# A change to a kernel

A Trainium2 kernel in raw Bass. Each change is traced through the code before it is run; then its result is given, and at the end why.

## The inputs

From the reference program:

~~~python
D_MODEL = 1024
BATCH = 1
SEQ = 512
DEPTH = 2
N_EVEN = (DEPTH + 1) // 2
N_ODD = DEPTH // 2
MIX_WIDTH = D_MODEL
EPS = 1e-6
HG_DIM = 128
HG_WIDTH = MIX_WIDTH // 2
HG_HEADS = HG_WIDTH // HG_DIM
DA_HEAD_DIM = 64
DA_V_DIM = 2 * DA_HEAD_DIM
DA_WIDTH = MIX_WIDTH - HG_WIDTH
DA_HEADS = DA_WIDTH // DA_V_DIM
DA_QK_WIDTH = DA_HEADS * 2 * DA_HEAD_DIM
Q_BLOCK = 128
GLA_HEADS = 4
GLA_DK = MIX_WIDTH // 2 // GLA_HEADS
GLA_DV = MIX_WIDTH // GLA_HEADS
GLA_GATE_RANK = 16
GLA_TAU = 16.0
CHUNK = 64
N_GROUPS = 4
EXPERTS_PER_GROUP = 4
N_EXPERTS = N_GROUPS * EXPERTS_PER_GROUP
TOP_K = 2
D_EXPERT = D_MODEL // 2
EVEN_SIZES = (HG_WIDTH, HG_WIDTH, HG_WIDTH, HG_WIDTH, DA_QK_WIDTH, DA_QK_WIDTH, DA_WIDTH)
EVEN_IN = 3584
ODD_SIZES = (GLA_HEADS * GLA_DK, GLA_HEADS * GLA_DK, GLA_HEADS * GLA_DV, MIX_WIDTH, GLA_GATE_RANK)
ODD_IN = 3088
kernel_name = 'hybrid_hgrn2_diffattn_gla_hmoe'
~~~

The reference program's inputs, by name, type and shape:

~~~text
x: float32 [1, 512, 1024]
attn_norm: float32 [2, 1024]
ffn_norm: float32 [2, 1024]
even_w_in: float32 [1, 1024, 3584]
even_w_out: float32 [1, 1024, 1024]
hg_lb_logits: float32 [1, 512]
hg_o_norm: float32 [1, 128]
da_q_norm: float32 [1, 64]
da_k_norm: float32 [1, 64]
da_lambda: float32 [1, 4, 64]
da_subln: float32 [1, 128]
odd_w_in: float32 [1, 1024, 3088]
gla_w_alpha: float32 [1, 16, 512]
gla_b_alpha: float32 [1, 512]
gla_o_norm: float32 [1, 256]
odd_w_out: float32 [1, 1024, 1024]
moe_w_group: float32 [2, 1024, 4]
moe_b_group: float32 [2, 4]
moe_w_router: float32 [2, 4, 1024, 4]
moe_b_router: float32 [2, 4, 4]
moe_w_gate: float32 [2, 16, 1024, 512]
moe_w_up: float32 [2, 16, 1024, 512]
moe_w_down: float32 [2, 16, 512, 1024]
~~~

## The kernel

This version passes the check below. Parts that the changes do not touch are left out, as marked.

~~~python
from contextlib import ExitStack
import concourse.bass as bass
from concourse import mybir
F32 = mybir.dt.float32
F32R = mybir.dt.float32r
I32 = mybir.dt.int32
U8 = mybir.dt.uint8
ALU = mybir.AluOpType
ACT = mybir.ActivationFunctionType
AX = mybir.AxisListType.X
P = 128
EPS = 1e-6
NEG = -1e30
class PsumBanks:
    def __init__(self, full, free):
        self.full, self.free = full, free
        self.count = [0] * 8
        self.last = [None] * 8
        self.uses = {}
    def plan(self, key, banks):
        s = banks[0]
        before = sorted({self.last[b] for b in banks if self.last[b] is not None})
        self.count[s] += 1
        self.uses[key] = (s, self.count[s], before)
        for b in banks:
            self.last[b] = (s, self.count[s])
    def plan_loop(self, key, banks, rounds):
        s = banks[0]
        self.uses[key] = (s, self.count[s] + 1, [])
        self.count[s] += rounds
        for b in banks:
            self.last[b] = (s, self.count[s])
    def acquire(self, pe, key):
        for s, n in self.uses[key][2]:
            pe.wait_ge(self.free[s], n)
    def acquire_in_loop(self, pe, key, i):
        s, n, _ = self.uses[key]
        pe.wait_ge(self.free[s], i + (n - 1))
    def wait_full(self, eng, key, i=0):
        s, n, _ = self.uses[key]
        eng.wait_ge(self.full[s], i + n)
    def filled(self, key):
        return self.full[self.uses[key][0]]
    def freed(self, key):
        return self.free[self.uses[key][0]]
class Chain:
    def __init__(self, eng, sem):
        self.eng, self.sem, self.n, self.i, self.per = eng, sem, 0, None, 0
    def __call__(self, ins):
        self.n += 1
        ins.then_inc(self.sem, 1)
        if self.i is None:
            self.eng.wait_ge(self.sem, self.n)
        else:
            self.eng.wait_ge(self.sem, self.i * self.per + self.n)
    def enter(self, i, per):
        self.i, self.per, self.start = i, per, self.n
    def leave(self, rounds):
        assert self.n - self.start == self.per
        self.n = self.start + self.per * rounds
        self.i = None
def build(nc, t):
    x_in = t["x"]
    B, T, D = x_in.shape
    NT = T // P
    KD = D // P
    NL = t["attn_norm"].shape[0]
    HW = t["hg_lb_logits"].shape[1]
    NH = 4
    DK = P
    DVS = (t["hg_o_norm"].shape[1], t["gla_o_norm"].shape[1])
    DA_D = t["da_q_norm"].shape[1]
    RANK = t["gla_w_alpha"].shape[1]
    NG, EPG = t["moe_w_group"].shape[2], t["moe_w_router"].shape[3]
    NE = NG * EPG
    NR = NG + NE
    DE = t["moe_w_gate"].shape[3]
    CAP = 96
    NX = (2 * T - 1) // CAP
    NB = NE + NX
    NBC = 32
    NEVER = (NE - 1) * CAP
    FULLS = T // CAP
    GC = 512
    LAM0 = 0.2
    QSCALE = float(DK) ** -0.5
    DASCALE = float(DA_D) ** -0.5
    GATE_SCALE = 1.0 / 16.0
    LEVELS = 7
    assert NG == EPG
    assert (B, NT, KD, NL, HW, DE, NH * DVS[1]) == (1, 4, 8, 2, 512, 512, D) and NB <= NBC
    EVEN = [("dv", 6), ("dq", 4), ("dk", 5), ("f", 1), ("q", 0), ("v", 2), ("g", 3)]
    ODD = [("v", 2), ("q", 0), ("k", 1), ("v2", 3), ("g", 4), ("g2", 5)]
    MIX = [EVEN, ODD]
# ... lines 95 to 135 left out
            def weighted(n):
                return [("gw", *rest[n][1:])] if rest[n][2] in ("g", "g2") else []
# ... lines 138 to 159 left out
    def norm_steps(n):
        u = [("proj", n // 2, MIX[n // 2][0][0], i) for i in range(NT)]
        halves = [("half", *k[1:]) for k in u]
        x, stat, h, hT = ([(kind, n, i) for i in range(NT)] for kind in ("x", "stat", "h", "hT"))
        own = [("split", n // 2, 0, q) for q in range(4)]
        if n == 0:
            return [stat[0], stat[1], h[0], own[0], hT[0], *own[1:], h[1], halves[0], hT[1], stat[2], h[2], u[0], hT[2], stat[3],
                    h[3], u[1], hT[3], u[2], halves[3], u[3]]
        p = [("p", n, i) for i in range(NT)]
        return [x[0], x[1], p[0], own[0], stat[0], h[0], p[1], own[1], hT[0], own[2], own[3], stat[1], halves[0], h[1],
                x[2], p[2], hT[1], stat[2], u[0], h[2], x[3], p[3], hT[2], stat[3], u[1], h[3], hT[3], u[2],
                halves[3], u[3]]
    sums = [[("x", 0), ("x", 1), ("p", 0), ("p", 1), ("x", 2), ("p", 2), ("x", 3), ("p", 3)],
            [("x", 0), ("x", 1), ("x", 2), ("p", 0), ("p", 1), ("x", 3), ("p", 2), ("p", 3)]]
    def x_count(l, kind, i):
        if kind == "wo":
            return 4 * NT * l + i + 1
        upto = sums[l][:sums[l].index((kind, i)) + 1]
        return 4 * NT * l + NT + sum(2 if k == "x" else 1 for k, _ in upto)
# ... lines 179 to 181 left out
        def next_group(s):
            g = names.index(s[2]) if s[0] == "proj" else len(names) + s[2]
            return [("split", l, g + 1, q) for q in range(4)] if g < len(names) + 1 else [()] * 4
# ... lines 185 to 191 left out
    STEPS = [with_splits(l, norm_steps(2 * l) + mixer_steps(l)) for l in range(NL)]
    NBK = [NH * dv // GC for dv in DVS]
    ctx = ExitStack()
    with ctx:
# ... lines 196 to 198 left out
        def at(name, shape, dt, offset):
            return nc.alloc_sbuf_tensor_at(name, shape, dt, offset=offset)
        def size_of(shape, dt):
            n = 1 if dt == U8 else 4
            for s in shape[1:]:
                n *= s
            return n + (-n % 64)
        def sb(name, shape, dt=F32):
            o = cursor[0]
            cursor[0] += size_of(shape, dt)
            return at(name, shape, dt, o)
        def sem(name):
            return ctx.enter_context(nc.semaphore(name))
        x = sb("x_sb", [P, NT, D])
        KB = 1024
# ... lines 214 to 217 left out
        PIECES = 6
# ... lines 219 to 222 left out
        ones = sb("ones", [P, P])
        triu = sb("tri_before", [P, P])
        negmask = sb("causal_neg", [P, P])
        iota_f = sb("iota_free", [P, P])
# ... lines 227 to 260 left out
        def ar(name, kb, shape, dt=F32):
            return at(name, shape, dt, arena + kb * KB)
# ... lines 263 to 265 left out
        Q, K, C = ar("Q", 48, [P, NH, T]), ar("K", 56, [P, NH, T]), ar("C", 64, [P, NH, T])
        keT = ar("keT", 64, [P, NT - 1, NH * P])
        G = ar("G", 72, [P, NT, D])
# ... lines 269 to 274 left out
        AT = ar("AT", 96, [P, NT, NH, P])
        S = [[ar(f"S{l}_{i}", kb, [P, NH, DVS[l]]) for i, kb in enumerate(kbs)]
             for l, kbs in enumerate(((104, 106, 108), (104, 108, 88)))]
        QE = Q[:].rearrange("p h n -> p (h n)")
        ii, jj, xx, m1_, m2_ = (at(name, [P, P], I32, arena + 104 * KB + 4 * P * n) for n, name in enumerate(
            ("iota_i", "iota_j", "iota_x", "mask_1", "mask_2")))
        lbt = at("lb_tmp", [P, 2, NH], F32, arena + 104 * KB + 4 * P * 5)
        assert arena + 112 * KB <= nc.sbuf_usable_end
        def wgtT(par):
            return G[:, par, 0:GC]
        def stag(par):
            return G[:, 2 + par, 0:GC]
        xg = ar("xg", 16, [P, D])
        xgTh, xgTl = ar("xgT_high", 20, [P, 2, KD, CAP], F32R), ar("xgT_low", 26, [P, 2, KD, CAP], F32R)
        xgT = ar("xgT", 20, [P, KD, CAP])
        whi = ar("weight_high", 64, [P, 2, KD, GC], F32R)
        yg = [at(f"yg{k}", [P, D], F32, o) for k, o in enumerate(
            [arena + (48 + 4 * k) * KB for k in range(4)] + [ring + 48 * KB, ring + 52 * KB, arena + 68 * KB, arena + 72 * KB])]
        y_last = ar("y_last", 64, [P, D])
        yb = at("yb", [P, D], F32, ring + 48 * KB)
        ex = at("ex", [P, DE], F32, ring + 52 * KB)
        act = at("act", [P, DE], F32, ring + 54 * KB)
        cursor[0] = arena + 96 * KB
        actT = at("actT", [P, DE // P, CAP], F32, cursor[0])
        actTh = sb("actT_high", [P, DE // P, CAP], F32R)
        actTl = sb("actT_low", [P, DE // P, CAP], F32R)
        ohj = sb("ohj", [P, 2 * NT, CAP])
        ohb = sb("ohb", [P, 2 * NT, NBC])
        lastT = sb("last_onehot_T", [CAP, T])
        idx = sb("idx", [CAP, NBC], I32)
        idxcol = sb("idxcol", [CAP, 1], I32)
        rt = {}
        for name, shape in dict(
            L=[NT, NR], ge=[NT * (NG + 1), NG, NG], dif=[NT * (NG + 1), NG, NG], cnt=[NT * (NG + 1), NG],
            nth=[2, NT, NG + 1, NG], gmax=[NT], eg=[NT, NG], gsum=[NT], m12=[2, NT], e2=[NT], den=[NT],
            wt=[2, NT], OH=[2, NT, NE], tok=[2, NT, NE], M=[NT + 1, NE], R=[NT + 1, NE], rk=[2, NT], nx=[NE], off=[NE],
            q=[NT, NE], j=[NT, NE], b=[NT, NE], tA=[2, NT, NE], bc=[2, NT], jc=[2, NT], jz=[2, NT], sl=[2, NT],
            w_of=[2, NT], w_last=[NT], ein=[16, NE],
            ein2=[16, NE], eidf=[16],
        ).items():
            if name == "ein":
# ... lines 316 to 319 left out
        w_places = [arena + 48 * KB, ring + 16 * KB, ring, ring + 32 * KB, arena + 32 * KB, arena]
        ew = [at(f"expert_w{j}", [P, KD, GC], F32, o) for j, o in enumerate(w_places)]
        ew_lo = [at(f"expert_w_low{j}", [P, KD, GC], F32R, o) for j, o in enumerate(w_places)]
        PS = ctx.enter_context(nc.psum_tensor("PS", [P, 8, GC], F32))
        hbuf = [nc.dram_tensor(f"h_rows{l}", (T, D), F32).ap() for l in range(NL)]
        ybuf = [nc.dram_tensor(f"y_rows{l}", (NB * CAP, D), F32).ap() for l in range(NL)]
# ... lines 326 to 339 left out
        consts = sem("consts_ready")
# ... lines 341 to 378 left out
        def stage_root(what, u):
            return NT + (NT if what == "dk" else 0) + u + 1
        def in_parts(s):
            return s[0] != "xT"
        def unit_bank(s):
            return s[3] % 2 if s[1] == 0 and s[2] in ("dk", "f", "q") else s[3]
# ... lines 385 to 445 left out
        def bank(key):
            return PS[:, bk.uses[key][0], :]
        def wide(key, dv):
            b = bk.uses[key][0]
            return PS[:, b:b + NH * dv // GC, :].rearrange("p a b -> p (a b)")
        def expert_loop(eng, body, link=None):
# ... lines 452 to 465 left out
        SPLITS = 4
        KS = KD // SPLITS
        GATE, DOWN, UP, LAST = 2, 3, 4, 3 * NE - 1
        def place(l, p0, par):
            return (p0 + 3 * par) % 6
        def wait_loaded(eng, l, p0, b, par):
            r = (p0 + 3 * par) // 6
            eng.wait_ge(ew_loaded[place(l, p0, par)], b * 8 + (16 * (8 * l + r + 1) - 8 * par))
        def high_count(l, pos, part):
            return SPLITS * (3 * NE * l + pos) + part + 1
        LOWS = 3 * SPLITS - 1
        def low_count(l, pos, part):
            done = SPLITS * (pos - 2) - (pos - 2) // 3
            return (SPLITS * (3 * NE - 2) - (NE - 1)) * l + done + part + 1
        def parts(l, p0, par, part):
            j = place(l, p0, par)
            r = slice(part * KS, (part + 1) * KS)
            return ew[j][:, r], whi[:, (p0 + par) % 2, r], ew_lo[j][:, r]
        def odd_half(a, e):
            return a.rearrange("p (m two j) -> p m two j", two=2, j=1 << (e - 1))[:, :, 1]
        def piece(g, q):
            n = 4 * g + q
            r = slice(2 * q, 2 * q + 2)
            return n, raw[g % 2][:, r], g_hi[:, n % PIECES], raw_lo[g % 2][:, r]
        def group_k(g, k):
            return g_hi[:, (4 * g + k // 2) % PIECES, k % 2], raw_lo[g % 2][:, k]
        def scaled_count(l, e, p):
            return (2 * LEVELS + 3) * l + (2 * e + p if e else 1)
        block = ctx.enter_context(nc.Block())
        @block.sync
        def _(sp):
            def load_group(n, src):
                if n - 2 in reader:
                    bk.wait_full(sp, reader[n - 2])
                sp.dma_start(raw[n % 2][:], src).then_inc(w_loaded[n % 2], 16)
            def cols(w, c):
                return w[:, c * GC:(c + 1) * GC].rearrange("(k p) n -> p k n", p=P)
            def param(dst, src, s):
                sp.dma_start(dst, src, allow_slow_non_contiguous=True).then_inc(s, 16)
            def load_heads_params():
                param(lb[:, 0:NH], t["hg_lb_logits"][0].rearrange("(h p) -> p h", p=P), par1)
                for half in range(2):
                    param(dqw[half * DA_D:(half + 1) * DA_D, :], t["da_q_norm"].rearrange("a n -> n a"), par1)
                    param(dkw[half * DA_D:(half + 1) * DA_D, :], t["da_k_norm"].rearrange("a n -> n a"), par1)
                param(lamv[:], t["da_lambda"].rearrange("a b n -> a (b n)").broadcast_to([P, 4 * DA_D]), par1)
                param(subw[:], t["da_subln"].broadcast_to([P, DVS[0]]), par1)
                param(onw[:, 0:DVS[0]], t["hg_o_norm"].broadcast_to([P, DVS[0]]), on_loaded)
            def load_router(l):
                param(rw[:, :, 0:NG], t["moe_w_group"][l].rearrange("(k p) g -> p k g", p=P), rw_loaded)
                for g in range(NG):
                    param(rw[:, :, NG + g * EPG:NG + (g + 1) * EPG],
                          t["moe_w_router"][l, g].rearrange("(k p) e -> p k e", p=P), rw_loaded)
                param(nwT[:], t["ffn_norm"][l].rearrange("(k p) -> p k", p=P), rw_loaded)
                param(rb[:, 0:NG], t["moe_b_group"][l:l + 1, :].broadcast_to([P, NG]), rw_loaded)
                param(rb[:, NG:], t["moe_b_router"][l:l + 1].rearrange("a g e -> a (g e)").broadcast_to([P, NE]),
                      rw_loaded)
            def load_late_params(l):
                n = 2 * l + 1
                sp.wait_ge(h_ready, NT * n)
                param(normw[:], t["ffn_norm"][l:l + 1, :].broadcast_to([P, D]), nw_loaded)
                load_router(l)
                if l == 0:
                    param(balpha[:], t["gla_b_alpha"][0].rearrange("(h p) -> p h", p=P), par2)
                    param(walpha[0:RANK, :], t["gla_w_alpha"][0], par2)
                    param(wa[:], t["odd_w_in"][0][:, NH * 2 * DK + 2 * D:].rearrange("(k p) n -> p k n", p=P), par2)
# ... lines 531 to 536 left out
            for l in range(NL):
# ... lines 538 to 547 left out
                def load(name, e, dst, done):
                    src = t["moe_w_" + name][l, bass.ds(e, 1)].rearrange("a (k p) n -> p (a k) n", p=P)
                    if name == "down":
                        dst = dst.rearrange("p (k c) n -> p k (c n)", c=2)
                    sp.dma_start(dst, src).then_inc(done, 16)
                def expert(name, e, p0, par=0):
                    j = place(l, p0, par)
                    load(name, e, ew[j][:], ew_loaded[j])
                def taken(name, b):
                    bk.wait_full(sp, (name, l), b)
                    sp.sem_inc(group_taken, 1)
# ... lines 559 to 571 left out
                def block_loads(b, par, before="down"):
                    taken(before, b - 1 if before == "down" else b)
                    expert("down", b + 1, DOWN + 3, par)
                    taken("up", b)
                    expert("up", b + 2, UP + 3, par)
                    if not (isinstance(b, int) and b == NE - 3):
                        taken("gate", b + 1)
                        expert("gate", b + 3, GATE + 6, par)
# ... lines 580 to 614 left out
        def _(pool):
            pool.memset(ident[:], 0.0).then_inc(consts, 1)
            pool.memset(ones[:], 1.0).then_inc(consts, 1)
            pool.memset(negmask[:], 0.0).then_inc(consts, 1)
            pool.memset(neghalf[:], -0.5).then_inc(consts, 1)
            pool.wait_ge(consts, 4)
            pool.affine_select(out=ident[:], in_=ident[:], compare_op=ALU.not_equal, fill=1.0, base=0,
                               pattern=[[-1, P]], channel_multiplier=1).then_inc(consts, 1)
            pool.affine_select(out=triu[:], in_=ones[:], compare_op=ALU.is_gt, fill=0.0, base=0,
                               pattern=[[1, P]], channel_multiplier=-1).then_inc(consts, 1)
            pool.affine_select(out=negmask[:], in_=negmask[:], compare_op=ALU.is_ge, fill=NEG, base=0,
                               pattern=[[-1, P]], channel_multiplier=1).then_inc(consts, 1)
            pool.iota(iota_f[:], [[1, P]], base=0, channel_multiplier=0,
                      allow_small_or_imprecise_dtypes=True).then_inc(consts, 1)
            pool.iota(tok_id[:], [[P, NT]], base=0, channel_multiplier=1,
                      allow_small_or_imprecise_dtypes=True).then_inc(consts, 1)
            pool.iota(ii[:], [[1, P]], base=0, channel_multiplier=0).then_inc(consts, 1)
            pool.iota(jj[:], [[0, P]], base=0, channel_multiplier=1).then_inc(consts, 1)
            pool.memset(y_last[0:CAP, :], 0.0).then_inc(zero_ready, 1)
            def store_zeros():
                pool.wait_ge(zero_ready, 1)
                for l in range(NL):
                    pool.dma_start(ybuf[l][NEVER:NEVER + CAP, :], y_last[0:CAP, :]).then_inc(zero_stored, 16)
            def gather(l, b, col, n0, done):
                pool.tensor_copy(idxcol[:], idx[:, bass.ds(b, 1)]).then_inc(col, 1)
                pool.wait_ge(col, n0)
                pool.sem_inc(gather_issued, 1)
                pool.indirect_dma_start(xg[0:CAP, :], None, hbuf[l][:], bass.IndirectOffsetOnAxis(idxcol[:], 0)
                                        ).then_inc(done, 16)
            roots = [0]
            def power(dst):
                roots[0] += 1
                pool.wait_ge(mean_ready, roots[0])
                pool.tensor_tensor(dst, dst, neghalf[:, 0:dst.shape[-1]], ALU.pow).then_inc(root_ready, 1)
            def gather_outputs(l, rows):
                for k in range(2 * NT):
                    i, c = divmod(k, 2)
                    if k == 5:
                        bk.wait_full(pool, ("actT", l), NE - 1)
                    pool.indirect_dma_start(yg[k][:], None, ybuf[l][0:rows], bass.IndirectOffsetOnAxis(
                        slot[:, c, i:i + 1], 0)).then_inc(yg_sem[k], 16)
            for l in range(NL):
# ... lines 657 to 670 left out
                def next_rows(b):
                    bk.wait_full(pool, ("xgT", l), b - 1)
                    gather(l, b, idxcol_ready, b + (l * (NE - 2) - 1), gathered)
                def up_low(b, par):
                    w, hi, lo = parts(l, UP, par, SPLITS - 1)
                    pool.wait_ge(w_hi, b * (3 * SPLITS) + high_count(l, UP, SPLITS - 1))
                    pool.tensor_tensor(lo, w, hi.bitcast(F32), ALU.subtract).then_inc(w_lo_pool, 1)
                next_rows(2)
                next_rows(3)
# ... lines 680 to 690 left out
                with pool.If(more > 0):
                    pool.wait_ge(y_stored, 16 * (NE - 1) * (l + 1))
                    pool.wait_ge(ov_idx[l], 1)
                    with pool.Fori(0, NX) as b:
                        pool.wait_ge(ov_pe[l], b * 4 + 1)
                        gather(l, b + NE, ov_col[l], b + 1, ov_gathered[l])
                    pool.wait_ge(ov_act[l], 4 * NX)
                    gather_outputs(l, NB * CAP)
                with pool.If(more < 1):
                    pool.wait_ge(y_stored, 16 * (NE - 1) * (l + 1))
                    gather_outputs(l, NE * CAP)
        @block.scalar
        def _(sc):
            link = Chain(sc, a_step)
            act_ = sc.activation
            etmp_uses = [0]
            def take_etmp():
                if etmp_uses[0]:
                    sc.wait_ge(etmp_free, etmp_uses[0])
                etmp_uses[0] += 1
            def param(dst, src, s):
                sc.dma_start(dst, src, allow_slow_non_contiguous=True).then_inc(s, 16)
            def load_norm(n):
                if n:
                    sc.wait_ge(h_ready, NT * n)
                w = t["attn_norm"] if n % 2 == 0 else t["ffn_norm"]
                param(normw[:], w[n // 2:n // 2 + 1, :].broadcast_to([P, D]), nw_loaded)
            def row_stat(n, i):
                if etmp_uses[0]:
                    sc.wait_ge(etmp_free, etmp_uses[0])
                act_(etmp[:].rearrange("p a b -> p (a b)"), x[:, i], ACT.Square,
                     accum_out=xss[:, i:i + 1]).then_inc(sq_done, 1)
                sc.wait_ge(sq_done, NT * n + i + 1)
            def head_norm(key, dv, copy=None):
                nbk = NH * dv // GC
                z = PS[:, bk.uses[key][0]:bk.uses[key][0] + nbk, :]
                bk.wait_full(sc, key)
                take_etmp()
                if copy is not None:
                    link(act_(copy.unsqueeze(1), z, ACT.Copy))
                    link(act_(etmp[:, 0:nbk], z, ACT.Square))
                    sc.sem_inc(e_ready, 1)
                    sc.sem_inc(bk.freed(key), 1)
                else:
                    act_(etmp[:, 0:nbk], z, ACT.Square).then_inc(e_ready, 1)
            load_norm(0)
            for l in range(NL):
                def high(p0, b=0, par=0, which=range(SPLITS)):
                    wait_loaded(sc, l, p0, b, par)
                    for part in which:
                        w, hi, _ = parts(l, p0, par, part)
                        act_(hi, w, ACT.Copy).then_inc(w_hi, 1)
                for s in STEPS[l]:
                    kind = s[0]
# ... lines 745 to 750 left out
                    elif kind == "split":
# ... lines 752 to 761 left out
                        if g and q >= 2:
                            sc.wait_ge(piece_done, 2 * (g - 1) + q - 1)
                        act_(hi, w, ACT.Copy).then_inc(g_hi_ready, 1)
                    elif kind == "alpha":
                        sc.wait_ge(par2, 16 * 3)
                        act_(wah[:], wa[:], ACT.Copy).then_inc(wa_ready, 1)
                    elif kind == "stat":
                        _, n, i = s
# ... lines 770 to 774 left out
                    elif kind in ("hT", "oT", "xT"):
                        i = s[2]
                        cols = slice(i * P, (i + 1) * P)
                        if in_parts(s):
                            for g in range(2):
                                bk.wait_full(sc, (*s, g))
                                act_(hTh[:, 4 * g:4 * g + 4, cols], bank((*s, g)).rearrange("p (k n) -> p k n", k=4),
                                     ACT.Copy).then_inc(hTh_ready, 1)
                        else:
                            key = (*s, 0)
# ... lines 785 to 849 left out
                    elif kind == "da":
# ... lines 851 to 862 left out
                        if i < NT * NH:
# ... lines 864 to 868 left out
                            for c in range(2):
                                link(act_(prob[:, i % 2, c, 0:n], PS[:, s0 + c, 0:n], ACT.Exp, scale=DASCALE,
                                          bias=nb[:, i % 2, c:c + 1], accum_out=sm[:, i % 2, c:c + 1]))
                            sc.sem_inc(p_ready, 1)
# ... lines 873 to 880 left out
                def rows_T(b, par):
                    key = ("xgT", l)
                    bk.wait_full(sc, key, b)
                    act_(xgTh[:, par].rearrange("p (g k) n -> p g (k n)", g=2), PS[:, 4:6, 0:4 * CAP], ACT.Copy).then_inc(xgTh_ready, 1)
                def silu(b):
                    bk.wait_full(sc, ("gate", l), b)
                    if l or not isinstance(b, int) or b:
                        sc.wait_ge(act_ready, b + l * NE)
                    link(act_(ex[0:CAP], bank(("gate", l))[0:CAP], ACT.Silu))
                    sc.sem_inc(ex_ready, 1)
                    sc.sem_inc(bk.freed(("gate", l)), 1)
                def block_act(b, par):
                    is_int = isinstance(b, int)
                    last = is_int and b == NE - 1
                    if not last:
                        bk.wait_full(sc, ("up", l), b)
                        high(DOWN, b, par)
                    key = ("actT", l)
                    bk.wait_full(sc, key, b)
                    act_(actTh[:].rearrange("p k n -> p (k n)"), bank(key)[:, 0:4 * CAP], ACT.Copy
                         ).then_inc(actTh_ready, 1)
                    if not last:
                        silu(b + 1)
                        high(UP, b, par)
                    if not (is_int and b >= NE - 2):
                        rows_T(b + 2, par)
                        bk.wait_full(sc, ("down", l), b)
                        high(GATE + 3, b, par)
                    key = ("down", l)
                    if last:
                        bk.wait_full(sc, key, b)
                        for c in range(2):
                            link(act_(y_last[0:CAP, c * GC:(c + 1) * GC], PS[0:CAP, 2 + c], ACT.Copy))
                            sc.sem_inc(y_ready, 1)
                        sc.sem_inc(bk.freed(key), 1)
                        return
                    if l or not is_int or b:
                        sc.wait_ge(y_stored, b * 16 + 16 * l * (NE - 1))
                    bk.wait_full(sc, key, b)
                    link(act_(yb[0:CAP].rearrange("p (c n) -> p c n", c=2), PS[0:CAP, 2:4], ACT.Copy))
                    sc.sem_inc(bk.freed(key), 1)
                    sc.dma_start(ybuf[l][bass.ds(b * CAP, CAP), :], yb[0:CAP, :]).then_inc(y_stored, 16)
                    if is_int and b == NE - 2:
                        high(LAST)
                rows_T(0, 0)
                silu(0)
                high(GATE, which=range(0, 2))
                rows_T(1, 1)
                high(GATE, which=range(2, SPLITS))
                key = ("lastT", l)
                bk.wait_full(sc, key)
                link(act_(lastT[:], bank(key)[0:CAP], ACT.Copy))
                sc.sem_inc(bk.freed(key), 1)
                expert_loop(sc, block_act, link)
                sc.wait_ge(eid_ready, l + 1)
                more = sc.value_load(eid[0:1, 15:16], min_val=0, max_val=NX)
                with sc.If(more > 0):
                    sc.wait_ge(y_stored, 16 * (NE - 1) * (l + 1))
                    with sc.Fori(0, NX) as b:
                        sc.wait_ge(ov_pe[l], b * 4 + 2)
                        for g in range(2):
                            ins = act_(xgT[:, 4 * g:4 * g + 4], PS[:, 4 + g, 0:4 * CAP].rearrange(
                                "p (k n) -> p k n", k=4), ACT.Copy)
                        ins.then_inc(ov_act[l], 1)
                        sc.wait_ge(ov_pe[l], b * 4 + 3)
                        act_(ex[0:CAP], PS[0:CAP, 0, :], ACT.Silu).then_inc(ov_act[l], 1)
                        sc.wait_ge(ov_pe[l], b * 4 + 4)
                        act_(actT[:].rearrange("p k n -> p (k n)"), PS[:, 6, 0:4 * CAP], ACT.Copy
                             ).then_inc(ov_act[l], 1)
                        sc.wait_ge(ov_pe[l], b * 4 + 5)
                        act_(yb[0:CAP, :].rearrange("p (c n) -> p c n", c=2), PS[0:CAP, 2:4, :], ACT.Copy
                             ).then_inc(ov_y[l], 1)
                        sc.wait_ge(ov_y[l], b + 1)
# ... lines 954 to 958 left out
        def _(pe):
            pe.wait_ge(consts, 11)
            n_st = 0
            def three(out, pairs, first, final):
                (ah, al), (bh, bl) = pairs
                pe.matmul(out, ah, bh, start=first, stop=False)
                pe.matmul(out, ah, bl, start=False, stop=False)
                return pe.matmul(out, al, bh, start=False, stop=final)
            def rows_of_last(l, i):
                key = ("P", l, i)
                if i == 0:
                    pe.wait_ge(bk.freed(("lastT", l)), bk.uses[("lastT", l)][1])
                bk.acquire(pe, key)
                for c in range(2):
                    if i == 0:
                        pe.wait_ge(y_ready, 2 * l + c + 1)
                    ins = pe.matmul(PS[:, bk.uses[key][0] + c], lastT[:, i * P:(i + 1) * P],
                                    y_last[0:CAP, c * GC:(c + 1) * GC], start=True, stop=True)
                ins.then_inc(bk.filled(key), 1)
            for l in range(NL):
# ... lines 979 to 1181 left out
                M = rt["M"]
# ... lines 1183 to 1203 left out
                def wait_low(pos, b, part):
                    if pos < 2:
                        pe.wait_ge(w_lo_first, SPLITS * (2 * l + pos) + part + 1)
                    else:
                        if pos == UP and part == SPLITS - 1:
                            pe.wait_ge(w_lo_pool, b + (l * (NE - 1) + 1))
                        else:
                            pe.wait_ge(w_lo, b * LOWS + low_count(l, pos, part))
                def rows_T(b):
                    key = ("xgT", l)
                    pe.wait_ge(gathered, b * 16 + 16 * l * (NE - 1))
                    bk.acquire_in_loop(pe, key, b)
                    for c in range(KD):
                        ins = pe.transpose(PS[:, 4 + c // 4, c % 4 * CAP:(c % 4 + 1) * CAP],
                                           xg[0:CAP, c * P:(c + 1) * P], ident[0:CAP, 0:CAP])
                    ins.then_inc(bk.filled(key), 1)
                def act_T(b):
                    key = ("actT", l)
                    pe.wait_ge(act_ready, b + (l * NE + 1))
                    bk.acquire_in_loop(pe, key, b)
                    for c in range(DE // P):
                        ins = pe.transpose(bank(key)[:, c * CAP:(c + 1) * CAP], act[0:CAP, c * P:(c + 1) * P],
                                           ident[0:CAP, 0:CAP])
                    ins.then_inc(bk.filled(key), 1)
                def into(name, b, par, p0, b0, par0, midway=None):
                    key = (name, l)
                    hi, lo = whi[:, (p0 + par0) % 2], ew_lo[place(l, p0, par0)]
                    bk.acquire_in_loop(pe, key, b)
                    for k in range(KD):
                        if k % KS == 0:
                            wait_low(p0, b0, k // KS)
                        if k == KD // 2 and midway:
                            midway()
                        ins = three(bank(key)[0:CAP], ((xgTh[:, par, k], xgTl[:, par, k]),
                                                       (hi[:, k], lo[:, k])), k == 0, k == KD - 1)
                    ins.then_inc(bk.filled(key), 1)
                def block_pe(b, par):
                    is_int = isinstance(b, int)
                    last = is_int and b == NE - 1
                    if last:
                        act_T(b)
                    else:
                        pe.wait_ge(xgT_ready, b + (l * NE + 2))
                        into("gate", b + 1, 1 - par, GATE, b, par, lambda: act_T(b))
                    if not (is_int and b >= NE - 2):
                        rows_T(b + 2)
                    p0, b0, par0 = (LAST, 0, 0) if last else (DOWN, b, par)
                    hi, lo = whi[:, (p0 + par0) % 2], ew_lo[place(l, p0, par0)]
                    pe.wait_ge(actT_ready, b + (l * NE + 1))
                    key = ("down", l)
                    bk.acquire_in_loop(pe, key, b)
                    for k in range(DE // P):
                        wait_low(p0, b0, k)
                        for c in range(2):
                            ins = three(PS[0:CAP, 2 + c], ((actTh[:, k], actTl[:, k]),
                                                           (hi[:, 2 * k + c], lo[:, 2 * k + c])),
                                        k == 0, k == DE // P - 1)
                    ins.then_inc(bk.filled(key), 1)
                    if not last:
                        into("up", b + 1, 1 - par, UP, b, par)
                pe.wait_ge(xgT_ready, l * NE + 1)
                into("gate", 0, 0, 0, 0, 0)
                into("up", 0, 0, 1, 0, 0, lambda: rows_T(1))
                key = ("lastT", l)
                pe.wait_ge(last_ready, l + 1)
                bk.acquire(pe, key)
                for i in range(NT):
                    ins = pe.transpose(bank(key)[0:CAP, i * P:(i + 1) * P], ohj[:, i], ident[:])
                ins.then_inc(bk.filled(key), 1)
                expert_loop(pe, block_pe)
                pe.wait_ge(eid_ready, l + 1)
                more = pe.value_load(eid[0:1, 15:16], min_val=0, max_val=NX)
                with pe.If(more > 0):
                    pe.wait_ge(bk.freed(("down", l)), bk.uses[("down", l)][1] + NE - 1)
                    pe.wait_ge(ov_oh[l], 4 * NT)
                    for k in range(2 * NT):
                        ins = pe.matmul(PS[0:CAP, 0, 0:NBC], ohj[:, k], ohb[:, k], start=k == 0, stop=k == 2 * NT - 1)
                    ins.then_inc(ov_pe[l], 1)
                    with pe.Fori(0, NX) as b:
                        pe.wait_ge(ov_gathered[l], b * 16 + 16)
                        for c in range(KD):
                            ins = pe.transpose(PS[:, 4 + c // 4, c % 4 * CAP:(c % 4 + 1) * CAP],
                                               xg[0:CAP, c * P:(c + 1) * P], ident[0:CAP, 0:CAP])
                        ins.then_inc(ov_pe[l], 1)
                        pe.wait_ge(ov_act[l], b * 4 + 1)
                        pe.wait_ge(ov_loaded[l], b * 48 + 48)
                        for g in range(2):
                            for k in range(KD):
                                ins = pe.matmul(PS[0:CAP, g, :], xgT[:, k], ew[g][:, k, :], start=k == 0,
                                                stop=k == KD - 1)
                        ins.then_inc(ov_pe[l], 1)
# ... lines 1295 to 1310 left out
        def _(ve):
# ... lines 1312 to 1315 left out
            def wait_e():
                e_uses[0] += 1
                ve.wait_ge(e_ready, e_uses[0])
            def rsqrt(dst, sums, n):
                roots[0] += 1
                ts(dst, sums, 1.0 / n, EPS, ALU.mult, ALU.add).then_inc(mean_ready, 1)
                ve.wait_ge(root_ready, roots[0])
# ... lines 1323 to 1339 left out
            def constants():
# ... lines 1341 to 1356 left out
                link(ts(subw[:], subw[:], 1.0 - LAM0, None, ALU.mult))
                ve.wait_ge(consts, 11)
                link(tt(xx[:], ii[:], jj[:], ALU.bitwise_xor))
                link(tt(m1_[:], ii[:], jj[:], ALU.is_gt))
# ... lines 1361 to 1369 left out
            def add_gathered(l, i):
                for c in range(2):
                    k = 2 * i + c
                    ve.wait_ge(yg_sem[k], 16 * (l + 1))
                    if c:
                        ve.wait_ge(x_new, x_count(l, "x", i) - 1)
                    stt(x[:, i], yg[k][:], rt["wt"][:, c, i:i + 1], x[:, i], ALU.mult, ALU.add).then_inc(x_new, 1)
            def add_last(l, i):
                key = ("P", l, i)
                bk.wait_full(ve, key)
                ve.wait_ge(x_new, x_count(l, "x", i))
                xs = x[:, i].rearrange("p (c n) -> p c n", c=2)
                b = bk.uses[key][0]
                link(stt(xs, PS[:, b:b + 2], rt["w_last"][:, i:i + 1], xs, ALU.mult, ALU.add))
                ve.sem_inc(x_new, 1)
                ve.sem_inc(bk.freed(key), 1)
            for l in range(NL):
                def first_low(pos, which):
                    for part in which:
                        w, hi, lo = parts(l, pos, 0, part)
                        ve.wait_ge(w_hi, high_count(l, pos, part))
                        tt(lo, w, hi.bitcast(F32), ALU.subtract).then_inc(w_lo_first, 1)
                for s in STEPS[l]:
                    kind = s[0]
# ... lines 1394 to 1430 left out
                    elif kind == "split":
                        g = first_group[l] + s[2]
                        n, w, hi, lo = piece(g, s[3])
                        ve.wait_ge(g_hi_ready, n + 1)
                        tt(lo, w, hi.bitcast(F32), ALU.subtract).then_inc(g_lo_ready, 1)
                    elif kind == "alpha":
                        ve.wait_ge(wa_ready, 1)
                        tt(wal[:], wa[:], wah[:].bitcast(F32), ALU.subtract).then_inc(wa_ready, 1)
                        ve.wait_ge(par2, 16 * 3)
                        bk.wait_full(ve, s)
# ... lines 1441 to 1548 left out
                    elif kind == "da":
# ... lines 1550 to 1564 left out
                        if 0 <= i < NT * NH:
# ... lines 1566 to 1569 left out
                            p0, p1 = (prob[:, i % 2, c, 0:n] for c in range(2))
                            stt(p0, p1, rs[:, i, 1:2], p0, ALU.mult, ALU.add).then_inc(wgt_ready, 1)
                        i -= 2
                        if i >= 0 and i % NH == NH - 1:
# ... lines 1574 to 1627 left out
                for c in range(2):
# ... lines 1629 to 1631 left out
                    ve.sem_inc(oh_ready, 1)
                def low(p0, b=0, par=0, which=range(SPLITS)):
                    for part in which:
                        w, hi, lo = parts(l, p0, par, part)
                        ve.wait_ge(w_hi, b * (3 * SPLITS) + high_count(l, p0, part))
                        tt(lo, w, hi.bitcast(F32), ALU.subtract).then_inc(w_lo, 1)
                def rows_T(b, par):
                    key = ("xgT", l)
                    ve.wait_ge(xgTh_ready, b + (l * NE + 1))
                    def halves_of(a):
                        return a.rearrange("p (g k) n -> p g (k n)", g=2)
                    link(tt(halves_of(xgTl[:, par]), PS[:, 4:6, 0:4 * CAP], halves_of(xgTh[:, par].bitcast(F32)),
                            ALU.subtract))
                    ve.sem_inc(xgT_ready, 1)
                    ve.sem_inc(bk.freed(key), 1)
                def times_up(b):
                    ve.wait_ge(ex_ready, b + (l * NE + 1))
                    if l or not isinstance(b, int) or b:
                        s_, n_, _ = bk.uses[("actT", l)]
                        ve.wait_ge(bk.full[s_], b + (n_ - 1))
                    bk.wait_full(ve, ("up", l), b)
                    link(tt(act[0:CAP], bank(("up", l))[0:CAP], ex[0:CAP], ALU.mult))
                    ve.sem_inc(act_ready, 1)
                    ve.sem_inc(bk.freed(("up", l)), 1)
                def slots():
                    for of, by in (("bc", "b"), ("jc", "j")):
                        link(tt(r["tA"], r["OH"], r[by].unsqueeze(1).broadcast_to(both), ALU.mult))
                        link(red(r[of], r["tA"], AX, ALU.add))
                    link(stt(r["jz"], r["bc"], float(NE - 1), r["jc"], ALU.not_equal, ALU.mult))
                    link(stt(r["sl"], r["bc"], float(CAP), r["jz"], ALU.mult, ALU.add))
                    link(cp(slot[:], r["sl"]))
                def further():
                    it8 = iota_f[:, 0:16].unsqueeze(2).broadcast_to([P, 16, NE])
                    off8 = r["off"].unsqueeze(1).broadcast_to([P, 16, NE])
                    nx8 = r["nx"].unsqueeze(1).broadcast_to([P, 16, NE])
                    link(tt(r["ein"], it8, off8, ALU.subtract))
                    link(tt(r["ein2"], r["ein"], nx8, ALU.is_lt))
                    link(stt(r["ein2"], r["ein"], 0.0, r["ein2"], ALU.is_ge, ALU.mult))
                    link(tt(r["ein2"], r["ein2"], iota_f[:, 0:NE].unsqueeze(1).broadcast_to([P, 16, NE]), ALU.mult))
                    link(red(r["eidf"], r["ein2"], AX, ALU.add))
                    link(red(r["eidf"][:, 15:16], r["nx"], AX, ALU.add))
                    link(cp(eid[:], r["eidf"]))
                    ve.sem_inc(eid_ready, 1)
                def block_ve(b, par):
                    is_int = isinstance(b, int)
                    last = is_int and b == NE - 1
                    if not last:
                        low(DOWN, b, par, range(SPLITS - 1))
                    key = ("actT", l)
                    ve.wait_ge(actTh_ready, b + (l * NE + 1))
                    link(tt(actTl[:].rearrange("p k n -> p (k n)"), bank(key)[:, 0:4 * CAP],
                            actTh[:].rearrange("p k n -> p (k n)").bitcast(F32), ALU.subtract))
                    ve.sem_inc(actT_ready, 1)
                    ve.sem_inc(bk.freed(key), 1)
                    if not last:
                        low(DOWN, b, par, range(SPLITS - 1, SPLITS))
                        low(UP, b, par, range(SPLITS - 1))
                    if not (is_int and b >= NE - 2):
                        rows_T(b + 2, par)
                        low(GATE + 3, b, par)
                    if is_int and b == NE - 2:
                        low(LAST, which=range(SPLITS - 1))
                    if not last:
                        times_up(b + 1)
                    if is_int and b == NE - 2:
                        low(LAST, which=range(SPLITS - 1, SPLITS))
                    if is_int and b == 0:
# ... lines 1699 to 1711 left out
                for m in range(2, FULLS + 1):
                    link(stt(r["nx"], total, float(m * CAP), r["nx"], ALU.is_gt, ALU.add))
                link(ve.tensor_tensor_scan(r["off"], ones[:, 0:NE], r["nx"], 0.0, ALU.mult, ALU.add))
                link(tt(r["off"], r["off"], r["nx"], ALU.subtract))
                rows_T(0, 0)
                key = ("idx", l)
# ... lines 1718 to 1741 left out
                with ve.If(more > 0):
                    for k in range(2 * NT):
                        c, i = divmod(k, NT)
                        ts(ohj[:, k], iota_f[:, 0:CAP], r["jc"][:, c, i:i + 1], None, ALU.is_equal).then_inc(ov_oh[l], 1)
                        ts(ohb[:, k], iota_f[:, 0:NBC], r["bc"][:, c, i:i + 1], tok_id[:, i:i + 1],
                           ALU.is_equal, ALU.mult).then_inc(ov_oh[l], 1)
                    ve.wait_ge(ov_pe[l], 1)
                    cp(idx[:], PS[0:CAP, 0, 0:NBC]).then_inc(ov_idx[l], 1)
                    with ve.Fori(0, NX) as b:
                        ve.wait_ge(ov_act[l], b * 4 + 2)
                        ve.wait_ge(ov_pe[l], b * 4 + 3)
                        tt(act[0:CAP], PS[0:CAP, 1, :], ex[0:CAP], ALU.mult).then_inc(ov_ve[l], 1)
            for kind, i in sums[NL - 1]:
                (add_gathered if kind == "x" else add_last)(NL - 1, i)
_INS = ['x', 'attn_norm', 'ffn_norm', 'even_w_in', 'even_w_out', 'hg_lb_logits', 'hg_o_norm', 'da_q_norm',
        'da_k_norm', 'da_lambda', 'da_subln', 'odd_w_in', 'gla_w_alpha', 'gla_b_alpha', 'gla_o_norm', 'odd_w_out',
        'moe_w_group', 'moe_b_group', 'moe_w_router', 'moe_b_router', 'moe_w_gate', 'moe_w_up', 'moe_w_down']
def kernel(**inputs):
# ... lines 1760 to 1765 left out
    for name in _INS:
        a = _np.ascontiguousarray(inputs[name])
        arrays[f"in_{name}"] = a
        t[name] = nc.dram_tensor(f"in_{name}", a.shape, _mybir.dt.from_np(a.dtype), kind="ExternalInput").ap()
    t["out"] = nc.dram_tensor("out_x", inputs["x"].shape, _mybir.dt.float32, kind="ExternalOutput").ap()
# ... lines 1771 to 1774 left out
~~~

## The check

Each version is built for the chip and then run in the instruction-level simulator with its race detector on. The run must end, and the outputs must be finite and agree with the reference within bounds. A version can fail by a data race, a semaphore race, a deadlock, NaN or inf, wrong values, a read of memory that it has not written, or a refusal by the build. The simulator fills memory that was never written with NaN and refuses most reads of bytes that still belong to an earlier tile. The race detector takes semaphore waits and drains, with what follows from them, as order. Queue order serves between TensorE's matmuls and transposes, except in the row-tile case below; on another engine it does not order a compute instruction's write after an earlier compute instruction's read, whatever the distance. It also counts as data races, when nothing orders them, two engines on one PSUM bank and 32-partition quadrant, reads included; two matmuls from different row tiles of one tiling mode into one bank and quadrant; and two Pool instructions in which different Q7 cores both read or both write the same 16 partitions, the cores being counted from each operand's start partition. A wait on an engine's compute instruction covers its earlier compute instructions. Most reads of SBUF or PSUM bytes last written under another tensor's name are refused, padding included.

## Change 1, to the kernel above

~~~diff
--- before.py
+++ after.py
@@ -296,8 +296,9 @@
         act = at("act", [P, DE], F32, ring + 54 * KB)
         cursor[0] = arena + 96 * KB
         actT = at("actT", [P, DE // P, CAP], F32, cursor[0])
-        actTh = sb("actT_high", [P, DE // P, CAP], F32R)
-        actTl = sb("actT_low", [P, DE // P, CAP], F32R)
+        ACT_N = DE // P * CAP
+        actTh = sb("actT_high", [P, DE // P * CAP + P - CAP], F32R)
+        actTl = sb("actT_low", [P, DE // P * CAP + P - CAP], F32R)
         ohj = sb("ohj", [P, 2 * NT, CAP])
         ohb = sb("ohb", [P, 2 * NT, NBC])
         lastT = sb("last_onehot_T", [CAP, T])
@@ -703,6 +704,8 @@
         def _(sc):
             link = Chain(sc, a_step)
             act_ = sc.activation
+            for a in (actTh, actTl):
+                act_(a[:, ACT_N:], ones[:, 0:P - CAP], ACT.Copy)
             etmp_uses = [0]
             def take_etmp():
                 if etmp_uses[0]:
@@ -897,7 +900,7 @@
                         high(DOWN, b, par)
                     key = ("actT", l)
                     bk.wait_full(sc, key, b)
-                    act_(actTh[:].rearrange("p k n -> p (k n)"), bank(key)[:, 0:4 * CAP], ACT.Copy
+                    act_(actTh[:, 0:ACT_N], bank(key)[:, 0:4 * CAP], ACT.Copy
                          ).then_inc(actTh_ready, 1)
                     if not last:
                         silu(b + 1)
@@ -1229,13 +1232,14 @@
                     key = (name, l)
                     hi, lo = whi[:, (p0 + par0) % 2], ew_lo[place(l, p0, par0)]
                     bk.acquire_in_loop(pe, key, b)
-                    for k in range(KD):
-                        if k % KS == 0:
-                            wait_low(p0, b0, k // KS)
-                        if k == KD // 2 and midway:
+                    for n, k in enumerate((*range(KD - 2), KD - 1, KD - 2)):
+                        if n % KS == 0:
+                            wait_low(p0, b0, n // KS)
+                        if n == KD // 2 and midway:
                             midway()
-                        ins = three(bank(key)[0:CAP], ((xgTh[:, par, k], xgTl[:, par, k]),
-                                                       (hi[:, k], lo[:, k])), k == 0, k == KD - 1)
+                        wide = P if k < KD - 1 else CAP
+                        rows = [a[:, par].rearrange("p k n -> p (k n)")[:, k * CAP:k * CAP + wide] for a in (xgTh, xgTl)]
+                        ins = three(bank(key)[0:wide], (rows, (hi[:, k], lo[:, k])), n == 0, n == KD - 1)
                     ins.then_inc(bk.filled(key), 1)
                 def block_pe(b, par):
                     is_int = isinstance(b, int)
@@ -1254,9 +1258,9 @@
                     bk.acquire_in_loop(pe, key, b)
                     for k in range(DE // P):
                         wait_low(p0, b0, k)
+                        rows = [a[:, k * CAP:k * CAP + P] for a in (actTh, actTl)]
                         for c in range(2):
-                            ins = three(PS[0:CAP, 2 + c], ((actTh[:, k], actTl[:, k]),
-                                                           (hi[:, 2 * k + c], lo[:, 2 * k + c])),
+                            ins = three(PS[:, 2 + c], (rows, (hi[:, 2 * k + c], lo[:, 2 * k + c])),
                                         k == 0, k == DE // P - 1)
                     ins.then_inc(bk.filled(key), 1)
                     if not last:
@@ -1679,8 +1683,7 @@
                         low(DOWN, b, par, range(SPLITS - 1))
                     key = ("actT", l)
                     ve.wait_ge(actTh_ready, b + (l * NE + 1))
-                    link(tt(actTl[:].rearrange("p k n -> p (k n)"), bank(key)[:, 0:4 * CAP],
-                            actTh[:].rearrange("p k n -> p (k n)").bitcast(F32), ALU.subtract))
+                    link(tt(actTl[:, 0:ACT_N], bank(key)[:, 0:4 * CAP], actTh[:, 0:ACT_N].bitcast(F32), ALU.subtract))
                     ve.sem_inc(actT_ready, 1)
                     ve.sem_inc(bk.freed(key), 1)
                     if not last:
~~~

### Trace

1. The hunks, in order.
- Allocation: `actTh` and `actTl` become flat `[P, 416]` F32R (4·96+32), and `ACT_N` = 384. Everything placed after them by `sb` moves up 256 bytes in all.
- Scalar prologue: two new ACTIVATE copies write `a[:, ACT_N:]` (columns 384..415) from `ones[:, 0:32]`.
- Scalar `block_act`: the `actTh` write becomes the slice 0:384.
- PE `into`: the k order becomes 0..5, 7, 6. Stationary width is 128, except 96 for k = 7. The output is `bank(key)[0:wide]`.
- PE down product: stationary slices `k*96 : k*96+128`, output `PS[:, 2 + c]` on all 128 partitions.
- Vector: the `actTl` subtract is rewritten on 0:384.

2. Sizes and placement.
`size_of` gives 416·4 = 1664 bytes, which is 26·64, so there is no padding. `actT` is placed with `at(..., cursor[0])` and does not move the cursor. `actTh` therefore sits at arena+96 KB, bytes 0..1663, and `actTl` at bytes 1664..3327 of that place. Growth is 128 bytes each. The end of this region lies in partly omitted lines, so no total can be formed.

3. The `into` slices.
`xgTh[:, par]` flattens to 8·96 = 768 columns. k = 0 reads 0..127, k = 5 reads 480..607, k = 6 reads 576..703, and k = 7 reads 672..767 at width 96. None passes 768, and the two halves under `par` are not crossed. The 32 extra columns belong to block k+1, which `rows_T` writes whole in one Copy and one subtract before `xgT_ready`. These reads are of written bytes under the same name.

4. Does the swapped order break `wait_low`?
With n = 0, 2, 4, 6 the parts waited for are 0, 1, 2, 3. Position n = 6 uses k = 7 and n = 7 uses k = 6; both lie in part 3 (KS = 2). Positions 0..5 have k = n. `midway` fires at n = 4, as before. `wait_low(p0, b0, n // KS)` closes this.

5. Accumulation with mixed widths.
n = 0 uses k = 0, width 128, with `start` on its first matmul, so the bits of all four quadrants are cleared and the output is overwritten. At n = 6 the three matmuls write partitions 0..95, three whole quadrants. At n = 7 width 128 again adds on all four. The Trainium skill's PSUM page says the zero region is the bank times the quadrants written, so no stale bit enters rows 0..95. Rows 96..127 hold sums that the readers skip: `bank(("gate", l))[0:CAP]`, `bank(("up", l))[0:CAP]`. The local name `wide` hides the outer function only inside `into`, which does not call it.

6. Does quadrant 3 of the gate, up and down banks meet another engine?
Each group still begins with `bk.acquire_in_loop(pe, key, b)`, which is counted per bank rather than per quadrant. The readers increment `bk.freed(key)` after reading. The bank numbers of the plan are in left-out lines; the printed waits go by whole bank, so nothing printed reopens here.

7. The down slices.
k = 0 reads 0..127, k = 1 96..223, k = 2 192..319, k = 3 288..415. For k = 0..2 the extra columns are the next block, written by the Copy before `actTh_ready` and by the subtract before `actT_ready`. For k = 3 columns 384..415 come only from the prologue copies. The question is whether those bytes are validly written there and still hold that write.

8. The prologue's source.
The scalar program opens with `link = Chain(sc, a_step)`, `act_ = sc.activation`, then `act_(a[:, ACT_N:], ones[:, 0:P - CAP], ACT.Copy)`. Building the `Chain` issues no instruction, so the first scalar engine instruction reads `ones`. Its writer is Pool: `pool.memset(ones[:], 1.0).then_inc(consts, 1)`. The other readers wait: PE has `pe.wait_ge(consts, 11)`, Vector has `ve.wait_ge(consts, 11)` before its use of the iota tensors, and Pool itself waits at 4. Does scalar have any wait ahead of the copy? The printed beginning of the function is unbroken, and `load_norm(0)` and every wait come later in program order. The Trainium skill's architecture overview says that engines run in parallel and synchronise only through semaphores.
So the ACTIVATE read of `ones[:, 0:32]` and the Pool memset of the same bytes are ordered by nothing, in either direction. That is a read against a write on two engines, present in both copies. If the read runs first it also meets never-written bytes; if later, the values are right but the order is still missing.

9. Do the tail bytes survive?
`AT = ar("AT", 96, [P, NT, NH, P])` covers arena+96 KB..104 KB, 2048 words per partition. The tail of `actTh` is words 384..415, which is `AT[:, 0, 3, 0:32]`. The tail of `actTl` is words 800..831, which is `AT[:, 1, 2, 32:64]`. The prologue runs once, before the layer loop, and nothing rewrites the tails later: the loop writes touch 0:384 only. The mixer code writing `AT` lies in omitted lines, so the writes are not visible. If it fills those tiles, as the allocation suggests, the k = 3 read meets bytes last written under `AT`'s name. The expert phase comes much later than step 8 in any case. The prologue copies also carry no increment of their own.

10. Remaining hunks.
The rewritten Copy and subtract cover the same 384 columns as before, each within its operand, and `bank(key)[:, 0:4 * CAP]` matches in shape. The `.bitcast(F32)` of an F32R slice keeps its 4-byte size. The activation output in F32R from fp32 input matches the existing use for `actTh`. These close.

11. Weighing.
The missing order between the Pool memset of `ones` and the scalar copies exists on every schedule and involves the scalar engine's very first instruction, so it is met first. A read of never-written bytes at the same place depends on timing. The tail overlap with `AT` is a second fault, later and resting on unseen writers. The forecast is a data race on `ones`.

Verdict before the run: it fails with a data race (chance of passing: 3 in 100).

### Result

The version failed with a data race.

~~~text
RaceCondition: Single-core race (core 0)
READ(ones_58) without proper synchronization with prior op WRITE(ones_58) which is Pool instruction #6, but this READ is only synchronized with Pool instructions through #4.
Prior Instruction I-584 :  PL Memset out=[dt.float32@ones_58_set:[[128, 128], [1, 128]]] mode=Const constant=1065353216  update:S[consts_ready]++1
Current Instruction I-1042 : ACT Activation out=[dt.float32r@actT_high_146_set+384:[[416, 128], [1, 32]]] in=[dt.float32@ones_58_set:[[128, 128], [1, 32]], 0, 1, 0] func=ActivationFunctionType.Copy 
~~~

## Trying a fix

Step 8 found it: I-1042 is the prologue's first copy into `actT_high` at offset 384, and I-584, Pool #6, sets `ones`; the read is synchronized only through #4. Step 9's `AT` overlap likely follows, so the copies must move behind each layer's `lastT` wait.

~~~diff
--- before.py
+++ after.py
@@ -705,6 +705,4 @@
             link = Chain(sc, a_step)
             act_ = sc.activation
-            for a in (actTh, actTl):
-                act_(a[:, ACT_N:], ones[:, 0:P - CAP], ACT.Copy)
             etmp_uses = [0]
             def take_etmp():
@@ -933,4 +931,6 @@
                 key = ("lastT", l)
                 bk.wait_full(sc, key)
+                for a in (actTh, actTl):
+                    act_(a[:, ACT_N:], ones[:, 0:P - CAP], ACT.Copy)
                 link(act_(lastT[:], bank(key)[0:CAP], ACT.Copy))
                 sc.sem_inc(bk.freed(key), 1)
~~~

PE waits for `consts` at 11 before the `lastT` transposes, so the scalar wait orders the copies after the memset and after earlier PE reads of `AT`. The later `actTh_ready` and `actT_ready` carry them to the down product, in both layers. No count changes. The remaining risk is the 256-byte shift of later tiles, whose neighbours are partly in left-out lines; the printed overlaps give no conflict, so a pass is likely. Chance of passing: 80 in 100.

The patched version passed the check.

The run confirms that the race on `ones` is gone and nothing behind it fails; the patched version was not run on a chip. The patch cures the fault without a new wait, and gives up the single prologue write: the copies now run once per layer. The `AT` reads by PE that the forecast names are a guess at left-out lines. A `consts` wait at the head would order `ones` but leave step 9's overlap, so the place behind `lastT` is one that serves, not one that the reported race demands, as "must" in the try suggests.

## Why change 1 failed

The rule, from the check, is that a read of what another engine writes must be ordered after that write by semaphore waits or drains, with what follows from them. Before the change no printed scalar line read `ones`; PE has `pe.wait_ge(consts, 11)` at its head, and Vector has `ve.wait_ge(consts, 11)` in `constants()` before it reads `ii` and `jj`.

On a chip the read could take stale bytes into the tails. The Trainium skill's TensorE page gives `lhsT.T @ rhs`, so stationary columns 96..127 reach only output rows 96..127, and the printed readers take `PS[0:CAP, 2:4]` and `PS[0:CAP, 2 + c]`. By the printed code the output is unharmed.

The trace in hindsight. Step 8 decided it: it found no scalar wait ahead of the copy from `ones`, and the run stopped there. The sizes of steps 2, 3, 7 and 9 recount.

Step 9's second fault rests on left-out writers of `AT`, as it said, and no run showed it: the first stopped earlier, and the patched version writes the tails anew in each layer. The widened `into` and down products of steps 3 to 7 are borne out by the patched version's pass, in the simulator only.

To carry over. When a change adds an instruction that reads what another engine writes, look in the reader's own program, before the read, for a wait that covers the write, directly or through what follows from it; a wait in another engine's program does not serve by itself. If the destination shares bytes with an earlier-phase tensor, check also that the write comes after that tensor's last use before the read.
